# A change to a kernel

A Trainium2 kernel in raw Bass. Each change is traced through the code before it is run; then its result is given, and at the end why.

## The inputs

From the reference program:

~~~python
D_MODEL = 1024
BATCH = 1
SEQ = 256
DEPTH = 2
N_HEADS = 16
HEAD_DIM = D_MODEL // N_HEADS
ROPE_THETA = 10000.0
N_MIXERS = 2
DN_ALPHA = (2 * DEPTH) ** 0.25
DN_BETA = (8 * DEPTH) ** -0.25
LN_EPS = 1e-5
NEG = -1e30
FORCE = 1e9
NSA_KV_GROUPS = 4
NSA_HPG = N_HEADS // NSA_KV_GROUPS
NSA_KV_DIM = NSA_KV_GROUPS * HEAD_DIM
NSA_CMP_LEN = 32
NSA_CMP_STRIDE = 16
NSA_CMP_HIDDEN = 256
NSA_SEL_BLOCK = 64
NSA_SEL_TOPN = 16
NSA_WINDOW = 512
NSA_QB = 64
NSA_IN_DIM = D_MODEL + 6 * NSA_KV_DIM + 3 * N_HEADS
MOBA_BLOCK = 256
MOBA_TOPK = 3
MOBA_QB = 16
MOBA_IN_DIM = 3 * D_MODEL
N_EXPERTS = 16
N_GROUPS = 4
EXPERTS_PER_GROUP = N_EXPERTS // N_GROUPS
TOP_K = 2
D_EXPERT = 512
N_NSA_LAYERS = (DEPTH + 1) // 2
N_MOBA_LAYERS = DEPTH // 2
kernel_name = 'nsa_moba_interleaved_grouped_moe_deepnorm'
~~~

The reference program's inputs, by name, type and shape:

~~~text
x: float32 [1, 256, 1024]
nsa_w_in: float32 [1, 1024, 2608]
nsa_w_out: float32 [1, 1024, 1024]
nsa_cmp_k_w1: float32 [1, 2048, 256]
nsa_cmp_k_w2: float32 [1, 256, 64]
nsa_cmp_v_w1: float32 [1, 2048, 256]
nsa_cmp_v_w2: float32 [1, 256, 64]
nsa_cmp_k_pos: float32 [1, 32, 64]
nsa_cmp_v_pos: float32 [1, 32, 64]
moba_w_in: float32 [1, 1024, 3072]
moba_w_out: float32 [1, 1024, 1024]
router_w: float32 [1024, 16]
router_bias: float32 [16]
moe_w_gate: float32 [2, 16, 1024, 512]
moe_w_up: float32 [2, 16, 1024, 512]
moe_w_down: float32 [2, 16, 512, 1024]
ln_g: float32 [2, 2, 1024]
ln_b: float32 [2, 2, 1024]
~~~

## The kernel

This version passes the check below. Parts that the changes do not touch are left out, as marked.

~~~python
from collections import namedtuple
from contextlib import ExitStack
import numpy as np
import concourse.bass as bass
from concourse import mybir
F32 = mybir.dt.float32
F32R = mybir.dt.float32r
BF16 = mybir.dt.bfloat16
I32 = mybir.dt.int32
ALU = mybir.AluOpType
ACT = mybir.ActivationFunctionType
AX = mybir.AxisListType
P = 128
D, S = 1024, 256
T = S // P
KJ = D // P
H, DH = 16, 64
G, HPG = 4, 4
UNIT = 512
NEG = -1e30
ALPHA = 4.0 ** 0.25
EPS = 1e-5
CL, CS = 32, 16
NC = (S - CL) // CS + 1
CH = 256
E, EG = 16, 4
FE = 512
FJ = FE // P
PAIRS = E // 2
SLOTS = 64
ROUNDS = S // SLOTS
WBUF = 3
SLOT = 8
DUOS = PAIRS // 2
CONST = {}
# ... lines 36 to 41 left out
NCONST = _at
def constants():
    c = np.zeros((P, NCONST), np.float32)
    def put(name, a):
        at, n = CONST[name]
        c[:a.shape[0], at:at + n] = a.reshape(a.shape[0], n)
# ... lines 48 to 55 left out
    def rope(pos):
        ang = pos.astype(f)[:, None] * inv[None, :]
        cos, sin = np.cos(ang), np.sin(ang)
        return np.concatenate([cos, cos], 1), np.concatenate([-sin, sin], 1)
# ... lines 60 to 67 left out
    put("ccos", np.tile(cos, (G, 1)))
    put("csin", np.tile(sin, (G, 1)))
# ... lines 70 to 77 left out
def build(nc, x, consts, w_in0, w_out0, cmp_kw1, cmp_kw2, cmp_vw1, cmp_vw2, cmp_kpos, cmp_vpos,
          w_in1, w_out1, router_w, router_b, w_gate, w_up, w_down, ln_g, ln_b, out):
    ctx = ExitStack()
    with ctx:
        def sb(name, shape, dt=F32):
            return ctx.enter_context(nc.sbuf_tensor(name, shape, dt))
        def sem(name):
            return ctx.enter_context(nc.semaphore(name))
# ... lines 86 to 89 left out
        X = sb("X", [P, T, D])
# ... lines 91 to 99 left out
        rw = sb("rw", [P, KJ, E])
        identb = sb("identb", [P, P], BF16)
        causalb = sb("causalb", [P, P], BF16)
        cmaskb = sb("cmaskb", [P, T, CS], BF16)
        over = sb("over", [1, 2], I32)
        ps = ctx.enter_context(nc.psum_tensor("ps", [P, 8, 512], F32))
        def const(name):
            at, n = CONST[name]
            return cst[:, at:at + n]
        ident = const("ident")
        used = [0]
        def tiny(n):
            used[0] += n
            assert used[0] <= 832
            return small[:, used[0] - n:used[0]]
        qT = R2[:, :].rearrange("p (j t) -> p j t", j=KJ)
        OT = [R6[:, 1536 + j * S:1536 + (j + 1) * S] for j in range(6)] + [R5[:, 2560 + j * S:2560 + (j + 1) * S] for j in range(2)]
# ... lines 117 to 145 left out
        both = R4[:, D + 832:D + 896]
        Pm = wh[:, 0].rearrange("p (a e c) -> p a e c", a=T, e=4)
        GP = R4[:, 3 * FE:4 * FE].rearrange("p (a e c) -> p a e c", a=T, e=4)
# ... lines 149 to 156 left out
        mv = tiny(T * 2).rearrange("p (a s) -> p a s", a=T)
        ve = tiny(T)
        half = tiny(T)
        rstd = tiny(T)
        rb = tiny(E)
        sc = tiny(T * E).rearrange("p (a e) -> p a e", a=T)
        bs = tiny(T * E).rearrange("p (a e) -> p a e", a=T)
        cg = tiny(T * E * EG)
        ch = tiny(T * E * EG)
        rank = tiny(T * E)
        sel2 = tiny(T * E)
        gs = tiny(T * EG)
        gsel = tiny(T * EG)
        sel = tiny(T * E).rearrange("p (a e) -> p a e", a=T)
        wsum = tiny(T)
        pos = tiny(T * E).rearrange("p (a e) -> p a e", a=T)
        gate = tiny(T * E).rearrange("p (a e) -> p a e", a=T)
        slot_gate = tiny(1)
        cmax = tiny(T * H)
        csum = tiny(T * H)
        x_in, ident_in, c_in, s_in = sem("x_in"), sem("ident_in"), sem("c_in"), sem("s_in")
        landed = [[sem(f"landed{s}_{h}") for h in range(2)] for s in range(SLOT + 1)]
        w_hi, w_lo, w_used = sem("w_hi"), sem("w_lo"), sem("w_used")
        cmpw_used = sem("cmpw_used")
        bconst = sem("bconst")
        out_done = sem("out_done")
        padded, round_over = sem("padded"), sem("round_over")
        dve_step, pool_step = sem("dve_step"), sem("pool_step")
        LS = namedtuple("LS", "xt xh xt_sb proj rope_mul roped copied tr tr_copied s_done mx exp coef scaled "
                              "pt pt_sb pv ot_sb mix ln_in")
        L = LS(*(sem(n) for n in LS._fields))
        base = [LS(*[0] * len(LS._fields)),
                LS(xt=4, xh=4, xt_sb=4, proj=11, rope_mul=8, roped=8, copied=7, tr=8, tr_copied=8, s_done=16, mx=16, exp=16,
                   coef=16, scaled=16, pt=16, pt_sb=16, pv=16, ot_sb=8, mix=4, ln_in=32)]
        gates_t, gates_t_sb = sem("gates_t"), sem("gates_t_sb")
        kcvc_t, stat_done, gelu, hg_t, hgt_sb, w2_done, kc_rope, kc_add, kct, kct_sb, v_blocks = (
            sem(n) for n in "kcvc_t stat_done gelu hg_t hgt_sb w2_done kc_rope kc_add kct kct_sb v_blocks".split())
        c_scored, c_less, c_exp, c_scaled, c_t, c_t_sb = (sem(f"cmp_{n}") for n in "scored less exp scaled t t_sb".split())
        LN = namedtuple("LN", "stats rstd x_ready")
        N = LN(*(sem(f"ln_{n}") for n in LN._fields))
        def ready(k, t, w):
            return 2 * (k * T + t) + w + 1
        RT = namedtuple("RT", "xt xt_sb logits score sel pos hot table over xp xl ln_in")
        R = RT(*(sem(f"route_{n}") for n in RT._fields))
        rbase = [RT(*[0] * len(RT._fields)), RT(xt=4, xt_sb=4, logits=T, score=T, sel=T, pos=T, hot=1, table=1, over=1,
                                               xp=2 * T, xl=2 * T, ln_in=32)]
        RD = namedtuple("RD", "gate_half gate_done up_done gathered onehot gp silu h xe xa gt gsum ht ht_sb y0 y y_hi y_lo comb")
        main = RD(*(sem(f"{n}_main") for n in RD._fields))
        XD = namedtuple("XD", "w " + " ".join(RD._fields) + " shift")
        spare = [XD(*(sem(f"{n}_more{l}") for n in XD._fields)) for l in range(2)]
        NSA_COLS = [1024, 1536, 2048, 0, 512]
        ROPE0 = [2, 0]
        ROPED = [8, 8]
        LAST = [11, 12]
        U0 = [0, 7]
        OUT = [5, 6, 13, 14]
        STREAM = ([("unit", 0), ("unit", 1), ("unit", 2), ("cmp", 0), ("cmp", 1), ("unit", 3), ("unit", 4), ("unit", 5),
                   ("unit", 6)] + [("moe", n) for n in range(6 * PAIRS)] + [("unit", u) for u in range(7, 15)]
                  + [("moe", 6 * PAIRS + n) for n in range(6 * PAIRS)])
        AT = {what: c for c, what in enumerate(STREAM)}
        LASTROUND = 6 * PAIRS - 6
        EARLY = (SLOT + 1, SLOT + 2)
# ... lines 219 to 231 left out
        SLOT_OF, BEFORE = places_of_stream()
        in_halves = lambda what: what[0] != "moe" or what[1] % (6 * PAIRS) >= LASTROUND or what[1] % (6 * PAIRS) in EARLY
        def in_slot(what):
            n = SLOT_OF[AT[what]]
            return ring[:, n] if n < SLOT else extra
        def landing(what, h):
            c = AT[what]
            n = sum(1 for b in range(c + 1) if SLOT_OF[b] == SLOT_OF[c] and (h == 0 or in_halves(STREAM[b])))
            return landed[SLOT_OF[c]][h], 16 * n
        def wait_consumed(eng, what):
            kind, n = what
            if kind == "cmp":
                eng.wait_ge(cmpw_used, 1)
            elif kind == "moe":
                i, k = divmod(n, 6)
                eng.wait_ge((main.gate_done, main.up_done, main.y)[k // 2], i + 1)
            elif n in OUT:
                l, w = divmod(OUT.index(n), 2)
                eng.wait_ge(L.mix, base[l].mix + T + w + 1)
            else:
                eng.wait_ge(w_lo, chunk(n, KJ - 1) + 1)
        GATES = 5 * KJ
        chunk = lambda u, j: u * KJ + j if u < 5 else GATES + 1 + (u - 7) * KJ + j
        def wait_buffer(eng, c):
            c -= WBUF
            if c < 0:
                return
            if c == GATES:
                eng.wait_ge(L.proj, 11)
                return
            l, v, j = (0, c // KJ, c % KJ) if c < GATES else (1, (c - GATES - 1) // KJ, (c - GATES - 1) % KJ)
            if j == KJ - 1:
                eng.wait_ge(L.proj, base[l].proj + 2 * (v + 1))
            else:
                eng.wait_ge(w_used, (5 * l + v) * (KJ - 1) + j + 1)
        def ropes(l, n):
            return max(0, min(n + 1 - ROPE0[l], ROPED[l]))
        def copies(l, n):
            return min(n + 1, 6) + (n >= 10) if l == 0 else max(0, n + 1 - 8)
        ITEMS = [H, H // 2]
        def probs(m):
            t = m % T
            return (P1[m // 2 % 2] if t else P0).rearrange("p (a b k) -> p a b k", a=2, b=2)
        def heads_of(l, m):
            u = m // T
            return [u, u] if l == 0 else [2 * u, 2 * u + 1]
        def out_of(l, u, b):
            return ps[:, 6 + u % 2, 0:S] if l == 0 else ps[:, 6 + u % 2, b * S:(b + 1) * S]
        block = ctx.enter_context(nc.Block())
        @block.sync
        def _(sp):
            def unit_src(u):
                if u < 5:
                    return w_in0[:, NSA_COLS[u]:NSA_COLS[u] + UNIT]
                if u < 7:
                    return w_out0[:, (u - 5) * UNIT:(u - 4) * UNIT]
                if u < 13:
                    return w_in1[:, (u - 7) * UNIT:(u - 6) * UNIT]
                return w_out1[:, (u - 13) * UNIT:(u - 12) * UNIT]
            def slot_free(what):
                if BEFORE[AT[what]]:
                    wait_consumed(sp, BEFORE[AT[what]])
                elif SLOT_OF[AT[what]] == SLOT:
                    l = what[1] // (6 * PAIRS)
                    sp.wait_ge(L.mix, base[l].mix + 2 * T)
            def load_unit(u):
                what = ("unit", u)
                slot_free(what)
                for h in range(2):
                    sp.dma_start(in_slot(what).rearrange("p (j n) -> p j n", j=KJ)[:, 4 * h:4 * h + 4],
                                 unit_src(u).rearrange("(j p) n -> p j n", p=P)[:, 4 * h:4 * h + 4]
                                 ).then_inc(landing(what, h)[0], 16)
            def load_cmp(s, w):
                what = ("cmp", s)
                slot_free(what)
                for h in range(2):
                    m = slice(8 * h, 8 * h + 8)
                    sp.dma_start(in_slot(what).rearrange("p (m n) -> p m n", m=CL // 2)[:, m],
                                 w.rearrange("(m p) n -> p m n", p=P)[:, m]).then_inc(landing(what, h)[0], 16)
            def expert_src(l, e, k):
                one = bass.ds(e, 1) if not isinstance(e, int) else slice(e, e + 1)
                if k < 2:
                    return (w_gate, w_up)[k][l, one].rearrange("a (p j) n -> p (a j n)", p=P)
                return w_down[l, one].rearrange("a (p k) n -> p (a k n)", p=P)
            def load_expert(n):
                what = ("moe", n)
                slot_free(what)
                i, k = divmod(n, 6)
                l, i = divmod(i, PAIRS)
                sp.dma_start(in_slot(what), expert_src(l, 2 * i + k % 2, k // 2)).then_inc(landing(what, 0)[0], 16)
# ... lines 322 to 334 left out
            def load_ln(k, signal):
                l, s = k // 2, k % 2
                sp.dma_start(lnw[:, 0], ln_g[l, s:s + 1].to_broadcast([P, D])).then_inc(signal, 16)
                sp.dma_start(lnw[:, 1], ln_b[l, s:s + 1].to_broadcast([P, D])).then_inc(signal, 16)
            def spare_rounds(rd, l):
                with sp.Fori(0, ROUNDS - 1) as rho:
                    with sp.Fori(0, PAIRS) as i:
                        experts = [sp.snap(2 * i), sp.snap(2 * i + 1)]
                        sp.wait_ge(rd.gathered, sp.snap(2 * i + 2 * PAIRS * rho + 1))
                        for k in range(3):
                            for e in range(2):
                                sp.dma_start(ring[:, 2 * k + e], expert_src(l, experts[e], k)).then_inc(rd.w, 16)
                    sp.wait_ge(rd.comb, 2 * T * PAIRS * (rho + 1))
                    sp.sem_inc(round_over, 1)
            sp.dma_start(X[:, :, :], x.rearrange("(a p) c -> p a c", p=P)).then_inc(x_in, 16)
            sp.dma_start(cst[:, 0:P], consts[:, 0:P]).then_inc(ident_in, 16)
            load_unit(0)
            sp.dma_start(cst[:, P:], consts[:, P:]).then_inc(c_in, 16)
# ... lines 353 to 364 left out
            for l in range(2):
                B, C = base[l], rbase[l]
# ... lines 367 to 385 left out
                with sp.If(most > SLOTS):
                    sp.wait_ge(main.comb, 2 * T * PAIRS * (l + 1))
                    spare_rounds(spare[l], l)
            for a in range(T):
                sp.wait_ge(N.x_ready, ready(3, a, 1))
                sp.dma_start(out[a * P:(a + 1) * P, :], X[:, a]).then_inc(out_done, 16)
            sp.wait_ge(out_done, 16 * T)
        def bc(ap, axis, n):
            ap = ap.unsqueeze(axis)
            shape = list(ap.shape)
            shape[axis] = n
            return ap.to_broadcast(shape)
        V = [R4[:, 0:D].rearrange("p (a c) -> p a c", a=T), R4[:, :].rearrange("p (a c) -> p a c", a=T)]
        kT = R3[:, :].rearrange("p (j t) -> p j t", t=S)
        @block.tensor
        def _(pe):
            mm, tp = nc.tensor.matmul, nc.tensor.transpose
            def transpose_tile(a, signal, bank, wait):
                for w in range(2):
                    wait(w)
                    for jj in range(4):
                        j = 4 * w + jj
                        last = tp(ps[:, bank + w, jj * P:(jj + 1) * P], X[:, a, j * P:(j + 1) * P], ident)
                    last.then_inc(signal, 1)
            def project(l, i):
                B = base[l]
                n = 2 * i
                if n >= 4:
                    if ropes(l, n - 3):
                        pe.wait_ge(L.rope_mul, B.rope_mul + ropes(l, n - 3))
                    if copies(l, n - 3):
                        pe.wait_ge(L.copied, B.copied + copies(l, n - 3))
                for j in range(KJ):
                    c = chunk(U0[l] + i, j)
                    pe.wait_ge(w_lo, c + 1)
                    for a in range(T):
                        to, tok = ps[:, (n + a) % 4, :], slice(a * P, (a + 1) * P)
                        mm(to, xh[:, j, tok], wh[:, c % WBUF], start=(j == 0), stop=False)
                        mm(to, xh[:, j, tok], wl[:, c % WBUF], start=False, stop=False)
                        last = mm(to, xl[:, j, tok], wh[:, c % WBUF], start=False, stop=(j == KJ - 1))
                        if j == KJ - 1:
                            last.then_inc(L.proj, 1)
                    if j < KJ - 1:
                        last.then_inc(w_used, 1)
            def transpose_roped(l, r):
                B = base[l]
                pe.wait_ge(L.roped, B.roped + r + 1)
                if r >= 2:
                    pe.wait_ge(L.tr_copied, B.tr_copied + r - 1)
                elif l == 0:
                    pe.wait_ge(stat_done, 4)
                narrow = l == 0 and r < 4
                for b in range(2 if narrow else 4):
                    st = stage[r % 2]
                    last = tp(ps[:, 4 + r % 2, b * P:(b + 1) * P], st[:, b * P:(b + 1) * P], ident)
                last.then_inc(L.tr, 1)
            def scores(l, m):
                B = base[l]
                t, n = m % T, (m % T + 1) * P
                if m == 0:
                    pe.wait_ge(L.tr_copied, B.tr_copied + 8)
                    pe.wait_ge(L.copied, B.copied + copies(l, LAST[l] - 1))
                    pe.wait_ge(bconst, 3)
                if m >= 2:
                    pe.wait_ge(L.exp, B.exp + m - 1)
                half_ = [slice(64 * a, 64 * a + 64) for a in range(2)]
                to = [ps[:, 2 * t + a, 0:2 * n].rearrange("p (b k) -> p b k", b=2) for a in range(2)]
                for a in range(2):
                    mm(to[a][:, :, t * P:n], identb[:, :], bc(causalb[:, :], 1, 2), start=True, stop=False, skip_group_check=True)
                if l == 0:
                    jq = m // T
                    for a in range(2):
                        last = mm(to[a], qT[half_[a], jq, t * P:(t + 1) * P], kT[half_[a], jq // 4:jq // 4 + 3:2, 0:n],
                                  start=False, stop=True, skip_group_check=True)
                else:
                    for b, jq in enumerate(heads_of(l, m)):
                        for a in range(2):
                            last = mm(to[a][:, b], qT[half_[a], jq, t * P:(t + 1) * P], kT[half_[a], jq, 0:n],
                                      start=False, stop=True, skip_group_check=True)
                last.then_inc(L.s_done, 1)
            def transpose_probs(l, m):
                B = base[l]
                pe.wait_ge(L.scaled, B.scaled + m + 1)
                if m >= 1:
                    pe.wait_ge(L.pt_sb, B.pt_sb + m)
                p = probs(m)
                for a in range(2):
                    for b in range(2):
                        for k in range(m % T + 1):
                            at = (b * (m % T + 1) + k) * P
                            last = tp(ps[:, 4 + a, at:at + P], p[:, a, b, k * P:(k + 1) * P], ident)
                last.then_inc(L.pt, 1)
            def times_v(l, m):
                B = base[l]
# ... lines 480 to 485 left out
                for b, jq in enumerate(heads_of(l, m)):
                    for k in range(t + 1):
                        for a in range(2):
                            c = (256 * b + 64 * (2 * (jq // 4) + a)) if l == 0 else 128 * jq + 64 * a
                            last = mm(out_of(l, u, b)[64 * a:64 * a + 64, t * P:(t + 1) * P], V[l][:, k, c:c + DH],
                                      PTb[t][:, a, b, k], start=(t == 0 and b == 0), stop=False, skip_group_check=True)
                if l == 0 and t:
                    pe.wait_ge(c_t_sb, 1)
# ... lines 494 to 511 left out
            def compressed_probs_transposed():
                pe.wait_ge(c_scaled, 1)
                for u in range(2):
                    for t in range(T):
                        at = (t * 2 + u) * P
                        last = tp(ps[:, 7, u * S + t * P:u * S + (t + 1) * P], Pc[:, at:at + P], ident)
                last.then_inc(c_t, 1)
# ... lines 519 to 537 left out
            def mix_out(l, a, w, js):
                B, u = base[l], OUT[2 * l + w]
                for j in js:
                    if a == 0 and w == 0:
                        pe.wait_ge(L.ot_sb, B.ot_sb + j + 1)
                    if a == 0 and j % 4 == 0:
                        pe.wait_ge(*landing(("unit", u), j // 4))
                    last = mm(ps[:, 2 * a + w, :], OT[j][:, a * P:(a + 1) * P],
                              in_slot(("unit", u))[:, j * UNIT:(j + 1) * UNIT],
                              start=False, stop=(j == KJ - 1), skip_group_check=True)
                if j == KJ - 1:
                    last.then_inc(L.mix, 1)
            def seed(bank, a, w, stop):
                mm(ps[:, bank, :], const("alphai"), X[:, a, w * UNIT:(w + 1) * UNIT],
                   start=True, stop=stop, skip_group_check=True)
            def logits(l, a):
                pe.wait_ge(R.xt_sb, rbase[l].xt_sb + 2 * a + 2)
                for j in range(KJ):
                    last = mm(ps[:, 7 * a, 0:E], xTr[:, j, a * P:(a + 1) * P], rw[:, j, :],
                              start=(j == 0), stop=(j == KJ - 1))
                last.then_inc(R.logits, 1)
            def count_before(a):
                before, ones = const("before"), const("ones")
                if a == 0:
                    mm(ps[:, 1, 0:E], before, sel[:, 0], start=True, stop=True).then_inc(R.pos, 1)
                    return
                mm(ps[:, 7, E:2 * E], before, sel[:, 1], start=True, stop=False)
                mm(ps[:, 7, E:2 * E], ones, sel[:, 0], start=False, stop=True)
                for b in range(T):
                    last = mm(ps[0:1, 7, 2 * E:3 * E], ones[:, 0:1], sel[:, b], start=(b == 0), stop=(b == T - 1))
                last.then_inc(R.pos, 1)
            def gather_tile(bank, js, n, a):
                for at, j in enumerate(js):
                    for k in range(2):
                        last = mm(ps[:, bank, at * n:(at + 1) * n], Xp[k][:, a, j, :],
                                  Pm[:, a].rearrange("p e c -> p (e c)")[:, 0:n],
                                  start=(at == 0 and a == 0 and k == 0), stop=(a == T - 1 and k == 1), skip_group_check=True)
                return last
            def gather(rd, bank, js, n):
                for at, j in enumerate(js):
                    for a in range(T):
                        for k in range(2):
                            last = mm(ps[:, bank, at * n:(at + 1) * n], Xp[k][:, a, j, :],
                                      Pm[:, a].rearrange("p e c -> p (e c)")[:, 0:n],
                                      start=(a == 0 and k == 0), stop=(a == T - 1 and k == 1))
                last.then_inc(rd.gathered, 1)
# ... lines 584 to 596 left out
            def transpose_gates(rd, e0):
                for a in range(T):
                    last = tp(ps[:, 3, a * P:(a + 1) * P], GP[:, a, e0:e0 + 2].rearrange("p e c -> p (e c)"), ident)
                last.then_inc(rd.gt, 1)
            def transpose_hidden(rd):
                for k in range(FJ):
                    last = tp(ps[:, 0, k * P:(k + 1) * P], hid[:, k * P:(k + 1) * P], ident)
                last.then_inc(rd.ht, 1)
            def from_hidden(rd, slots, order, second=None):
                for n, (k, w) in enumerate(order):
                    if second and n == 4:
                        for to in second:
                            pe.wait_ge(*landing(to, 1))
                    for e in range(2):
                        at = (2 * k + w) * UNIT
                        last = mm(ps[64 * e:64 * e + 64, 2 + w, :], hT[:, k, 64 * e:64 * e + 64], slots[e][:, at:at + UNIT],
                                  start=(k == 0), stop=(k == FJ - 1))
                    if k == FJ - 1:
                        last.then_inc((rd.y0, rd.y)[w], 1)
            def combine(rd, b, counts, ws=range(2)):
                for w in ws:
                    pe.wait_ge(rd.y_lo, counts[w])
                    for a in range(T):
                        for k in range(2):
                            last = mm(ps[:, 4 + 2 * a + w, :], PmT[:, b, a, :], Yp[k][w],
                                      start=False, stop=(k == 1), skip_group_check=True)
                        last.then_inc(rd.comb, 1)
            def experts(l):
                rd = main
                pe.wait_ge(rd.onehot, DUOS * l + 1)
                for bank in range(4):
                    gather_tile(bank, (2 * bank, 2 * bank + 1), 4 * SLOTS, 1).then_inc(rd.gathered, 1)
                for i in range(PAIRS):
                    n, g = PAIRS * l + i, DUOS * l + i // 2
# ... lines 631 to 648 left out
                    if i == 0:
                        pe.wait_ge(R.over, rbase[l].over + 1)
                        seed(7, 1, 1, True)
                    if i:
                        combine(rd, (i - 1) % 2, (2 * n - 1, 2 * n), range(2) if more else (0,))
# ... lines 654 to 670 left out
                                    chunks[4:6])
                    if more:
                        pe.wait_ge(rd.xe, 2 * g + 2 + i % 2 + 1)
                        gather(rd, 1, (2 * part + 2, 2 * part + 3), 4 * SLOTS)
                combine(rd, 1, (2 * PAIRS * (l + 1) - 1, 2 * PAIRS * (l + 1)))
            def spare_round(rd, rho):
                with pe.Fori(0, PAIRS) as i:
                    n1 = pe.snap(i + PAIRS * rho + 1)
                    pe.wait_ge(rd.onehot, n1)
                    for half_ in range(2):
                        gather(rd, 2 + half_, range(4 * half_, 4 * half_ + 4), 2 * SLOTS)
                    pe.wait_ge(rd.xe, n1)
                    pe.wait_ge(rd.xa, n1)
                    pe.wait_ge(rd.w, 96 * n1)
                    to_hidden(0, XeT[0], 0, [ring[:, 0], ring[:, 1]], rd.gate_done)
                    to_hidden(1, XeT[0], 0, [ring[:, 2], ring[:, 3]], rd.up_done)
                    pe.wait_ge(rd.gp, n1)
                    transpose_gates(rd, 0)
                    pe.wait_ge(rd.h, n1)
                    transpose_hidden(rd)
                    pe.wait_ge(rd.gsum, n1)
                    pe.wait_ge(rd.ht_sb, n1)
                    from_hidden(rd, [ring[:, 4], ring[:, 5]], [(k, w) for w in range(2) for k in range(FJ)])
                    combine(rd, 0, (pe.snap(2 * i + 2 * PAIRS * rho + 1), pe.snap(2 * i + 2 * PAIRS * rho + 2)))
            pe.wait_ge(ident_in, 16)
            for l in range(2):
                B, C = base[l], rbase[l]
                for a in range(T):
                    transpose_tile(a, L.xt, 2 * a, (lambda w: pe.wait_ge(x_in, 16)) if l == 0 else
                                   (lambda w: pe.wait_ge(N.x_ready, ready(1, a, w))))
                pe.wait_ge(L.xt_sb, B.xt_sb + 4)
                project(l, 0)
                project(l, 1)
                if l == 0:
                    pe.wait_ge(L.copied, B.copied + 2)
                    for w in range(2):
                        for g in range(G):
                            for a in range(T):
                                blk = raw[:, a, G * w + g].rearrange("p u c -> p (u c)")
                                last = tp(ps[:, 4 + 2 * w + g // 2, (g % 2) * S + a * P:(g % 2) * S + (a + 1) * P], blk, ident)
                            if g % 2:
                                last.then_inc(kcvc_t, 1)
                    project(0, 2)
                    transpose_roped(0, 0)
                    transpose_roped(0, 1)
                    project(0, 3)
                    for w in range(2):
                        for h in range(2):
                            pe.wait_ge(*landing(("cmp", w), h))
                    pe.wait_ge(stat_done, 8)
                    for m in range(CL // 2):
                        for w in range(2):
                            last = mm(ps[64 * w:64 * w + 64, 6, 0:CH], stat_kv[w][:, m].rearrange("p g n -> p (g n)"),
                                      in_slot(("cmp", w))[:, m * CH:(m + 1) * CH], start=(m == 0), stop=(m == CL // 2 - 1))
                    last.then_inc(cmpw_used, 1)
# ... lines 726 to 737 left out
                    for xs in (xh, xl):
                        for j in range(KJ):
                            last = mm(ps[0:P, 2, 0:S], gate_w[:, j].rearrange("p k c -> p (k c)"), xs[:, j, :],
                                      start=(n == 0), stop=(n == 2 * KJ - 1))
                            n += 1
# ... lines 743 to 745 left out
                    for k in range(2):
                        mm(ps[0:64, 6, 0:DH], hgT[:, k, 0:64], w2[:, 0, k, :], start=(k == 0), stop=(k == 1))
                    for u in range(2):
                        for k in range(2):
                            last = mm(ps[:, 6, (1 + u) * DH:(2 + u) * DH], vcols[:, k, u],
                                      w2[:, 1, k, :], start=(k == 0), stop=(k == 1))
                    last.then_inc(w2_done, 1)
                    pe.wait_ge(gates_t_sb, 1)
                    for a in range(T):
                        last = mm(ps[:, 2, S + a * 64:S + a * 64 + 3 * H], gate_T[:, a * P:(a + 1) * P], both[:, 0:3 * H],
                                  start=(a == 0), stop=True, skip_group_check=True)
                    last.then_inc(L.proj, 1)
                    transpose_roped(0, 6)
                    transpose_roped(0, 7)
                    pe.wait_ge(kc_add, 1)
                    tp(ps[:, 7, 256:320], kcr[0:64, :], ident[0:64, 0:64]).then_inc(kct, 1)
                else:
                    for r in range(0, 8, 2):
                        transpose_roped(1, r)
                        transpose_roped(1, r + 1)
                        project(1, 2 + r // 2)
                attention(l)
                mix_out(l, 0, 0, range(6, KJ))
                mix_out(l, 0, 1, range(KJ))
                mix_out(l, 1, 0, range(KJ))
                transpose_tile(0, R.xt, 4, lambda w: pe.wait_ge(N.x_ready, ready(2 * l, 0, w)))
                mix_out(l, 1, 1, range(0, 4))
                logits(l, 0)
                mix_out(l, 1, 1, range(4, KJ))
                pe.wait_ge(R.sel, C.sel + 1)
                count_before(0)
                for w in range(2):
                    seed(4 + w, 0, w, True)
                transpose_tile(1, R.xt, 6, lambda w: pe.wait_ge(N.x_ready, ready(2 * l, 1, w)))
                logits(l, 1)
                pe.wait_ge(R.hot, C.hot + 1)
                pe.wait_ge(R.xl, C.xl + 2)
                for bank in range(4):
                    gather_tile(bank, (2 * bank, 2 * bank + 1), 4 * SLOTS, 0)
                seed(6, 1, 0, True)
                pe.wait_ge(R.sel, C.sel + 2)
                count_before(1)
                pe.wait_ge(R.xl, C.xl + 2 * T)
                experts(l)
                pe.wait_ge(R.over, C.over + 1)
                most = pe.value_load(over[0:1, 0:1], min_val=0, max_val=S)
                with pe.If(most > SLOTS):
                    with pe.Fori(0, ROUNDS - 1) as rho:
                        spare_round(spare[l], rho)
        @block.scalar
        def _(act):
            copy = nc.scalar.copy
            def transposed(dst, a, signal, at, done):
                act.wait_ge(signal, at + 2 * a + 1)
                copy(dst[:, 0:4, a * P:(a + 1) * P], ps[:, 4 + 2 * a, :].rearrange("p (j t) -> p j t", j=4)).then_inc(done, 1)
            def split_hi(u, j):
                c = chunk(u, j)
                if j % 4 == 0:
                    act.wait_ge(*landing(("unit", u), j // 4))
                wait_buffer(act, c)
                copy(wh[:, c % WBUF], in_slot(("unit", u))[:, j * UNIT:(j + 1) * UNIT]).then_inc(w_hi, 1)
            def tr_copy(l, r):
                B = base[l]
                act.wait_ge(L.tr, B.tr + r + 1)
                a = r % 2
                if l == 0 and r < 4:
                    dst, n = kT[:, 2 * (r // 2):2 * (r // 2) + 2, a * P:(a + 1) * P], 2
                elif l == 0:
                    dst, n = qT[:, 4 * (r // 2 - 2):4 * (r // 2 - 1), a * P:(a + 1) * P], 4
                else:
                    d = qT if r < 4 else kT
                    dst, n = d[:, 4 * (r // 2 % 2):4 * (r // 2 % 2) + 4, a * P:(a + 1) * P], 4
                copy(dst, ps[:, 4 + r % 2, 0:n * P].rearrange("p (b t) -> p b t", b=n)).then_inc(L.tr_copied, 1)
            def copy_rows(rd, xe, bank, js, n):
                copy(xe[:, js.start:js.stop, 0:n], ps[:, bank, :].rearrange("p (j c) -> p j c", c=n)).then_inc(rd.xa, 1)
            def silu(rd):
                nc.scalar.activation(sg, ps[:, 0, :], ACT.Silu).then_inc(rd.silu, 1)
            def scale_y(rd, w):
                nc.scalar.activation(Yp[0][w], ps[:, 2 + w, :], ACT.Copy, scale=slot_gate).then_inc(rd.y_hi, 1)
# ... lines 825 to 842 left out
            def spare_round(rd, rho):
                with act.Fori(0, PAIRS) as i:
                    n1 = act.snap(i + PAIRS * rho + 1)
                    act.wait_ge(rd.gathered, 2 * n1)
                    copy_rows(rd, XeT[0], 3, range(4, 8), 2 * SLOTS)
                    act.wait_ge(rd.gate_done, n1)
                    silu(rd)
                    act.wait_ge(rd.gsum, n1)
                    act.wait_ge(rd.y0, n1)
                    scale_y(rd, 0)
                    act.wait_ge(rd.y, n1)
                    scale_y(rd, 1)
            for l in range(2):
                B, C = base[l], rbase[l]
# ... lines 857 to 861 left out
                if l == 0:
                    for i in range(5):
                        for j in range(KJ):
                            split_hi(i, j)
                            if i == 1 and j in (1, 3):
                                n = j // 2
                                act.wait_ge(L.proj, B.proj + n + 1)
                                copy(raw[:, n], bc(ps[:, n, :].rearrange("p (g c) -> p g c", g=2 * G), 2, 2)).then_inc(L.copied, 1)
                            if i == 4 and j == 6:
                                act.wait_ge(cmpw_used, 1)
# ... lines 872 to 887 left out
                    for k in range(2):
                        copy(vcols[:, k].rearrange("p u (i c) -> p u i c", i=4),
                             bc(ps[:, 7, k * P + 64:(k + 1) * P].rearrange("p (u c) -> p u c", u=2), 2, 4)).then_inc(hgt_sb, 1)
                    act.wait_ge(gates_t, 1)
                    copy(gate_T, ps[:, 2, 0:S]).then_inc(gates_t_sb, 1)
# ... lines 893 to 900 left out
                    def values(c):
                        act.wait_ge(L.proj, B.proj + 9 + c)
                        copy(V[1][:, c % 2, (c // 2) * UNIT:(c // 2 + 1) * UNIT], ps[:, c % 4, :]).then_inc(L.copied, 1)
# ... lines 904 to 929 left out
                def rows_hi(a, w):
                    c = slice(64 * w, 64 * w + 64)
                    act.wait_ge(N.x_ready, ready(2 * l, a, w))
                    copy(Xp[0][:, a, :, c], X[:, a].rearrange("p (c j) -> p j c", j=KJ)[:, :, c]).then_inc(R.xp, 1)
# ... lines 934 to 949 left out
        def _(pool):
            tt = nc.gpsimd.tensor_tensor
            steps = [0]
            def step(ins):
                steps[0] += 1
                ins.then_inc(pool_step, 1)
                pool.wait_ge(pool_step, steps[0])
            def weigh(rd, e0, n):
                return tt(GP[:, :, 0:n], Pm[:, :, 0:n], bc(gate[:, :, e0], 3, SLOTS), ALU.mult).then_inc(rd.gp, 1)
            def experts(l):
                rd = main
                for g in range(DUOS):
                    n = DUOS * l + g
                    pool.wait_ge(rd.onehot, n + 1)
                    if g:
                        pool.wait_ge(rd.gt, 2 * n)
                    weigh(rd, slice(4 * g, 4 * g + 4), 4)
            def spare_round(rd, rho):
                with pool.Fori(0, PAIRS) as i:
                    pool.wait_ge(rd.onehot, pool.snap(i + PAIRS * rho + 1))
                    weigh(rd, bass.ds(2 * i, 2), 2)
# ... lines 971 to 974 left out
            for l in range(2):
                B, C = base[l], rbase[l]
# ... lines 977 to 985 left out
                for m in range(ITEMS[l]):
                    pool.wait_ge(L.coef, B.coef + m + 1)
                    tt(probs(m), probs(m), bc(coef[:, m % 3], 3, (m % T + 1) * P), ALU.mult).then_inc(L.scaled, 1)
                for k in (2 * l, 2 * l + 1):
                    for t in range(T):
# ... lines 991 to 1010 left out
        def _(dve):
# ... lines 1012 to 1014 left out
            def step(ins):
                steps[0] += 1
                ins.then_inc(dve_step, 1)
                dve.wait_ge(dve_step, steps[0])
            def transposed(dst, a, signal, at, done):
                dve.wait_ge(signal, at + 2 * a + 2)
                copy(dst[:, 4:8, a * P:(a + 1) * P], ps[:, 5 + 2 * a, :].rearrange("p (j t) -> p j t", j=4)).then_inc(done, 1)
            def mask_copies():
                dve.wait_ge(c_in, 16)
                copy(identb[:, :], ident).then_inc(bconst, 1)
                copy(causalb[:, :], const("causal")).then_inc(bconst, 1)
                copy(cmaskb[:, :, :], const("cmask").rearrange("p (t k) -> p t k", t=T)).then_inc(bconst, 1)
            def split_x(l, a):
                for w in range(2):
                    n = 2 * a + w
                    dve.wait_ge(L.xh, base[l].xh + n + 1)
                    j, t = slice(4 * w, 4 * w + 4), slice(a * P, (a + 1) * P)
                    tt(xl[:, j, t], ps[:, n, :].rearrange("p (j t) -> p j t", j=4), xh[:, j, t], ALU.subtract).then_inc(L.xt_sb, 1)
            def split_lo(u, j):
                c = chunk(u, j)
                dve.wait_ge(w_hi, c + 1)
                tt(wl[:, c % WBUF], in_slot(("unit", u))[:, j * UNIT:(j + 1) * UNIT], wh[:, c % WBUF], ALU.subtract).then_inc(w_lo, 1)
            def windows(w, gp):
                dve.wait_ge(s_in, 112)
                dve.wait_ge(kcvc_t, 2 * w + gp + 1)
                for par in range(2):
                    h = slice(64 * par, 64 * par + 64)
                    src = ps[h, 4 + 2 * w + gp, :].rearrange("p (g n m) -> p g n m", g=2, m=2 * 8)
                    for half_ in range(2):
                        s4 = src[:, :, half_:half_ + NC, par:16:2]
                        d4 = stat_kv[w][h, 8 * half_:8 * half_ + 8, 2 * gp:2 * gp + 2, 0:NC].rearrange("p m g n -> p g n m")
                        pp = bc(bc(posT[h, w, 8 * half_:8 * half_ + 8], 1, NC), 1, 2)
                        last = tt(d4, s4, pp, ALU.add)
                    last.then_inc(stat_done, 1)
            def rope(l, r):
                B = base[l]
# ... lines 1051 to 1066 left out
            def rope_mul(src, to, to_b, cos, sin):
                def like(v, m):
                    for n in src.shape[1:-1]:
                        v = v.unsqueeze(1)
                    return v.to_broadcast(list(src.shape[:-1]) + [m])
                tt(to, src, like(cos, DH), ALU.mult)
                tt(to_b[..., 0:32], src[..., 32:64], like(sin[:, 0:32], 32), ALU.mult)
                return tt(to_b[..., 32:64], src[..., 0:32], like(sin[:, 32:64], 32), ALU.mult)
            def attention_max(l, m):
                B = base[l]
                dve.wait_ge(L.s_done, B.s_done + m + 1)
                k = (m % T + 1) * P
                nc.vector.tensor_reduce(nmax[:, m % 2], ps[:, 2 * (m % T):2 * (m % T) + 2, 0:2 * k].rearrange("p a (b k) -> p a b k", b=2),
                                        AX.X, ALU.max, negate=True).then_inc(L.mx, 1)
            def compressed_less_max():
                dve.wait_ge(c_scored, 1)
                scores_ = ps[:, 6:8, 0:T * P].rearrange("p a (k n) -> p a k n", n=CS)
                pairs = lambda v: v.rearrange("p (k a) -> p a k", a=2)
                step(nc.vector.tensor_reduce(pairs(cmax), scores_, AX.X, ALU.max, negate=True))
                tt(Pc.rearrange("p (k a n) -> p a k n", a=2, n=CS), scores_, bc(pairs(cmax), 3, CS), ALU.add
                   ).then_inc(c_less, 1)
            def compressed_scale():
                dve.wait_ge(c_exp, 1)
                p3 = Pc.rearrange("p (h n) -> p h n", n=CS)
                step(nc.vector.tensor_reduce(csum, p3, AX.X, ALU.add))
                step(nc.vector.reciprocal(csum, csum))
                for t in range(T):
                    c = csum[:, t * H:(t + 1) * H].rearrange("p (u i a) -> p u i a", u=2, a=2)
                    last = tt(c, c, gates[:, t, 0:H].rearrange("p (u a i) -> p u i a", u=2, a=2), ALU.mult)
                step(last)
                tt(p3, p3, bc(csum, 2, CS), ALU.mult).then_inc(c_scaled, 1)
            def compressed_copy():
                dve.wait_ge(c_t, 1)
                copy(PTc, ps[:, 7, :].rearrange("p (u t) -> p u t", u=2)).then_inc(c_t_sb, 1)
            def coefficients(l, m):
                B = base[l]
# ... lines 1103 to 1112 left out
                last.then_inc(L.coef, 1)
            def half_stats(t, w, bank, signal, n):
                dve.wait_ge(signal, n)
                return nc.vector.bn_stats(bst[:, t, w, :], ps[:, bank + w, :])
            def layer_norm(k, t, bank, ln_in, ln_n):
                step(nc.vector.bn_aggr(mv[:, t], bst[:, t].rearrange("p w s -> p (w s)")))
                ts(ve[:, t:t + 1], mv[:, t, 1:2], EPS, None, ALU.add).then_inc(N.stats, 1)
# ... lines 1120 to 1133 left out
            def ranks(v, n, out_):
                c1 = cg[:, 0:n * EG * EG].rearrange("p (g i j) -> p g i j", i=EG, j=EG)
                low = bc(const("lower").rearrange("p (i j) -> p i j", i=EG), 1, n)
                step(tt(c1, bc(v, 2, EG), bc(v, 3, EG), ALU.subtract))
                step(tt(c1, c1, low, ALU.is_gt))
                step(nc.vector.tensor_reduce(out_, c1, AX.X, ALU.add))
            def choose(C, a):
                dve.wait_ge(R.score, C.score + a + 1)
                step(tt(bs[:, a], sc[:, a], rb, ALU.add))
                groups = lambda v: v.rearrange("p (g e) -> p g e", e=EG)
                b3, r3, s3, c3 = groups(bs[:, a]), groups(rank[:, 0:E]), groups(sel2[:, 0:E]), groups(ch[:, 0:E])
                ranks(b3, EG, r3)
                ts(s3, r3, 1.5, None, ALU.is_lt)
                step(stt(c3, r3, 1.5, b3, ALU.is_lt, ALU.mult))
                step(nc.vector.tensor_reduce(gs[:, 0:EG], c3, AX.X, ALU.add))
                ranks(gs[:, 0:EG].unsqueeze(1), 1, gsel[:, 0:EG].unsqueeze(1))
                stt(groups(sel[:, a]), bc(gsel[:, 0:EG], 2, EG), 0.5, s3, ALU.is_lt, ALU.mult).then_inc(R.sel, 1)
            def gate_values(C, a):
                dve.wait_ge(R.sel, C.sel + a + 1)
                w = ch[:, 0:E]
                step(tt(w, sc[:, a], sel[:, a], ALU.mult))
                step(nc.vector.tensor_reduce(wsum[:, a:a + 1], w, AX.X, ALU.add))
                step(nc.vector.reciprocal(wsum[:, a:a + 1], wsum[:, a:a + 1]))
                return ts(gate[:, a], w, wsum[:, a:a + 1], None, ALU.mult)
            def places(C, a):
                dve.wait_ge(R.pos, C.pos + a + 1)
                step(stt(pos[:, a], ps[:, 1, 0:E] if a == 0 else ps[:, 7, E:2 * E], 1.0, sel[:, a], ALU.add, ALU.mult))
            def one_hot_tile(a):
                return tt(Pm[:, a, 0:4], bc(const("slot"), 1, 4), bc(pos[:, a, 0:4], 2, SLOTS), ALU.is_equal)
            def one_hot(rd, e0, n):
                return tt(Pm[:, :, 0:n], bc(bc(const("slot"), 1, n), 1, T), bc(pos[:, :, e0], 3, SLOTS), ALU.is_equal
                          ).then_inc(rd.onehot, 1)
            def copy_rows(rd, xe, bank, js, n):
                copy(xe[:, js.start:js.stop, 0:n], ps[:, bank, :].rearrange("p (j c) -> p j c", c=n)).then_inc(rd.xe, 1)
            def hidden(rd):
                by_row = lambda v: v.rearrange("p (c k) -> p k c", k=FJ)
                tt(hid.rearrange("p (k c) -> p k c", k=FJ), by_row(sg), by_row(ps[:, 1, :]), ALU.mult).then_inc(rd.h, 1)
            def copy_hidden(rd):
                copy(hT, ps[:, 0, :].rearrange("p (k c) -> p k c", k=FJ)).then_inc(rd.ht_sb, 1)
            def slot_tables(rd, b):
                gt = ps[:, 3, 0:T * P]
                ts(PmT[:, b], gt.rearrange("p (a c) -> p a c", a=T), 0.0, None, ALU.is_gt)
                nc.vector.tensor_reduce(slot_gate, gt, AX.X, ALU.add).then_inc(rd.gsum, 1)
            def rest_y(rd, w):
                stt(Yp[1][w], ps[:, 2 + w, :], slot_gate, Yp[0][w], ALU.mult, ALU.subtract).then_inc(rd.y_lo, 1)
# ... lines 1179 to 1198 left out
                        part = 2 * (i % 2)
                        dve.wait_ge(rd.gathered, 4 * g + 4 + part + 1)
                        copy_rows(rd, XeT[(i // 2 + 1) % 2], 1, range(2 * part, 2 * part + 2), 4 * SLOTS)
                    for w in range(2):
                        dve.wait_ge(rd.y_hi, 2 * n + w + 1)
                        rest_y(rd, w)
            def spare_round(rd, rho):
                ts(pos, pos, float(-SLOTS), None, ALU.add).then_inc(rd.shift, 1)
                with dve.Fori(0, PAIRS) as i:
                    n1 = dve.snap(i + PAIRS * rho + 1)
                    dve.wait_ge(rd.shift, rho + 1)
                    one_hot(rd, bass.ds(2 * i, 2), 2)
                    dve.wait_ge(rd.gathered, 2 * n1)
                    copy_rows(rd, XeT[0], 2, range(0, 4), 2 * SLOTS)
                    dve.wait_ge(rd.silu, n1)
                    dve.wait_ge(rd.up_done, n1)
                    hidden(rd)
                    dve.wait_ge(rd.ht, n1)
                    copy_hidden(rd)
                    dve.wait_ge(rd.gt, n1)
                    slot_tables(rd, 0)
                    for w in range(2):
                        dve.wait_ge(rd.y_hi, dve.snap(2 * i + 2 * PAIRS * rho + w + 1))
                        rest_y(rd, w)
            for l in range(2):
                B, C = base[l], rbase[l]
                if l == 0:
                    for a in range(T):
                        split_x(0, a)
                    for i in range(5):
                        for j in range(KJ):
                            if i == 1 and j == 0:
                                mask_copies()
                            split_lo(i, j)
                            if i >= 2 and j in (2, 5):
                                rope(0, 2 * (i - 2) + j // 5)
                            if i in (2, 3) and j in (3, 6):
                                windows(i - 2, j // 6)
                    dve.wait_ge(w_hi, GATES + 1)
                    nc.vector.memset(gate_w[:, :, :, 3 * H:64].bitcast(F32), 0.0)
                    tt(both, ident[:, 0:64], ident[:, 64:128], ALU.add)
                    tt(gate_w[:, :, 1, 0:3 * H], wgt[:, :, :], gate_w[:, :, 0, 0:3 * H], ALU.subtract).then_inc(w_lo, 1)
                    for r in (6, 7):
                        rope(0, r)
                    dve.wait_ge(w2_done, 1)
                    n = 64
                    rope_mul(ps[0:n, 6, 0:DH], kca[0:n, :], kcb[0:n, :], const("ccos")[0:n, :], const("csin")[0:n, :]
                             ).then_inc(kc_rope, 1)
                    for a in range(2):
# ... lines 1248 to 1297 left out
                one_hot_tile(1).then_inc(main.onehot, 1)
                nc.vector.tensor_reduce(over[0:1, 0:1], ps[0:1, 7, 2 * E:3 * E], AX.X, ALU.max).then_inc(R.over, 1)
                experts(l)
                most = dve.value_load(over[0:1, 0:1], min_val=0, max_val=S)
# ... lines 1302 to 1317 left out
def kernel(**inputs):
# ... lines 1319 to 1335 left out
    for name, v in arrays.items():
        v = np.ascontiguousarray(v)
        feed[f"in_{name}"] = v
        args.append(nc.dram_tensor(f"in_{name}", v.shape, mybir.dt.from_np(v.dtype), kind="ExternalInput").ap())
    args.append(nc.dram_tensor("out", (S, D), F32, kind="ExternalOutput").ap())
# ... lines 1341 to 1344 left out
~~~

## The check

Each version is built for the chip and then run in the instruction-level simulator with its race detector on. The run must end, and the outputs must be finite and agree with the reference within bounds. A version can fail by a data race, a semaphore race, a deadlock, NaN or inf, wrong values, a read of memory that it has not written, or a refusal by the build. The simulator fills memory that was never written with NaN and refuses most reads of bytes that still belong to an earlier tile.

## Change 1, to the kernel above

~~~diff
--- before.py
+++ after.py
@@ -178,7 +178,7 @@
         landed = [[sem(f"landed{s}_{h}") for h in range(2)] for s in range(SLOT + 1)]
         w_hi, w_lo, w_used = sem("w_hi"), sem("w_lo"), sem("w_used")
         cmpw_used = sem("cmpw_used")
-        bconst = sem("bconst")
+        bconst, blank = sem("bconst"), sem("blank")
         out_done = sem("out_done")
         padded, round_over = sem("padded"), sem("round_over")
         dve_step, pool_step = sem("dve_step"), sem("pool_step")
@@ -407,6 +407,9 @@
                         j = 4 * w + jj
                         last = tp(ps[:, bank + w, jj * P:(jj + 1) * P], X[:, a, j * P:(j + 1) * P], ident)
                     last.then_inc(signal, 1)
+            def keep_warm(bank, n):
+                for _ in range(n):
+                    mm(ps[:, bank, :], identb[:, :], bc(causalb[:, :], 1, 4), start=True, stop=True, skip_group_check=True)
             def project(l, i):
                 B = base[l]
                 n = 2 * i
@@ -692,12 +695,16 @@
                     pe.wait_ge(rd.ht_sb, n1)
                     from_hidden(rd, [ring[:, 4], ring[:, 5]], [(k, w) for w in range(2) for k in range(FJ)])
                     combine(rd, 0, (pe.snap(2 * i + 2 * PAIRS * rho + 1), pe.snap(2 * i + 2 * PAIRS * rho + 2)))
-            pe.wait_ge(ident_in, 16)
+            pe.wait_ge(blank, 2)
             for l in range(2):
                 B, C = base[l], rbase[l]
+                keep_warm(4 if l == 0 else 1, 10 if l == 0 else 14)
+                if l == 0:
+                    pe.wait_ge(ident_in, 16)
                 for a in range(T):
                     transpose_tile(a, L.xt, 2 * a, (lambda w: pe.wait_ge(x_in, 16)) if l == 0 else
                                    (lambda w: pe.wait_ge(N.x_ready, ready(1, a, w))))
+                    keep_warm(4, 7)
                 pe.wait_ge(L.xt_sb, B.xt_sb + 4)
                 project(l, 0)
                 project(l, 1)
@@ -776,7 +783,9 @@
                 count_before(0)
                 for w in range(2):
                     seed(4 + w, 0, w, True)
+                keep_warm(6, 5)
                 transpose_tile(1, R.xt, 6, lambda w: pe.wait_ge(N.x_ready, ready(2 * l, 1, w)))
+                keep_warm(0, 3)
                 logits(l, 1)
                 pe.wait_ge(R.hot, C.hot + 1)
                 pe.wait_ge(R.xl, C.xl + 2)
@@ -1220,6 +1229,8 @@
                     for w in range(2):
                         dve.wait_ge(rd.y_hi, dve.snap(2 * i + 2 * PAIRS * rho + w + 1))
                         rest_y(rd, w)
+            nc.vector.memset(identb[:, :], 0.0).then_inc(blank, 1)
+            nc.vector.memset(causalb[:, :], 0.0).then_inc(blank, 1)
             for l in range(2):
                 B, C = base[l], rbase[l]
                 if l == 0:
~~~

### Trace

1. Hunks in order.
 - `blank` joins `bconst` as a new semaphore.
 - `keep_warm(bank, n)` is new: n matmuls with stationary `identb`, moving `bc(causalb,1,4)`, output all of `ps[:, bank, :]`.
 - At PE start, `ident_in` becomes `wait_ge(blank, 2)`. `keep_warm(4,10)` (l=0) or `keep_warm(1,14)` (l=1) opens each layer, `ident_in` follows for l=0, and `keep_warm(4,7)` follows each `transpose_tile`.
 - Before and after `transpose_tile(1, R.xt, 6)` come `keep_warm(6,5)` and `keep_warm(0,3)`.
 - DVE memsets `identb` and `causalb` to 0, each adding 1 to `blank`.

2. Does PE read the bf16 tables before anyone writes them? Two memsets raise `blank` to 1 and 2, and the first PE wait is for 2. Each increment sits on its memset, so it fires at completion. The tables are their own tensors, `sb("identb"...)` and `sb("causalb"...)`, with no DMA writing them. Nothing printed makes DVE wait before the memsets, and the memsets wait on nothing. `blank` is never cleared and is waited once. The reads are initialised.

3. Does `mask_copies` overwrite the tables while PE still reads the zeros? For l=0 the reads are 10, then 7 after tile 0, then 7 after tile 1. `mask_copies` waits on `c_in` alone, which says nothing about PE. DVE reaches it at i=1, j=0, after `split_lo(0,7)`, which waited for `w_hi` 8. ACT's eighth `split_hi` has c=7; `wait_buffer` gives c=4, v=0, j=4, so `w_used >= 5`. PE raises `w_used` to 5 at j=4 of `project(0,0)`, which is behind all 24 warm matmuls in the same stream. The Trainium skill's TensorE page states that MATMULs start and complete in program order, so that increment covers the earlier reads. The chain is PE warm reads, `w_used` 5, `w_hi` 8, DVE copy. A weaker chain through `L.xt` would miss the last seven; this one does not.

4. Is the DVE memset ordered against the later DVE copy of the same bytes? PE waited for both memsets before everything in step 3's chain, so they are complete by then. Layer 1 and the routing section read the final tables. PE has waited `bconst` 3 at m=0 of `scores`, and no later writer is printed.

5. Operands: `identb` [128,128] bf16 stationary, moving [128,4,128] with a zero step in the middle, 512 columns, output 512 fp32, one bank. `scores` already issues the same pair with a count of 2. The difference is that there the output is also three-dimensional, while here it is [128,512] against [128,4,128]. Element counts agree at 512. Whether the builder compares dimensions one by one is not settled by a printed line, and the verdict does not rest on it. The bf16 memsets are into SBUF and legal. The semaphore total is 148 before and 149 now, under the 256 on the core, of which some are reserved.

6. Bank 4, l=0. The first 10 precede any reader. The two groups of 7 come around transposes that write banks 0,1 and 2,3; ACT and DVE read those banks in `split_x` and its partner, not bank 4. The next users of bank 4 are PE transposes after the projections, the same engine writing later. No collision here.

7. Bank 1, l=1: `keep_warm(1,14)` runs before any `x_ready` wait, right behind `experts(0)`. Could DVE still be in `hidden` or `copy_rows` on bank 1? The last `combine` waits `y_lo` for 15 and 16 (n=7: 2·8−1 and 2·8). The sixteenth `rest_y` is the last DVE work of pair 7; `copy_rows` from bank 1 stands before `rest_y` in its iteration, and `hidden` must precede it since y comes from the hidden values. VectorE is strict FIFO. ACT's last step is the `scale_y` that `rest_y` awaits through `y_hi`. So bank 1 is quiet. Spare rounds end in `combine` with the same waits. The layer norm that runs meanwhile reads the combined output in banks 4 to 7, which bank 1 avoids.

8. Bank 4, l=1: here the bank held tile 0's combined sum, 4+2a+w with a=0, w=0. The seven matmuls follow `transpose_tile(0)`, whose lambda waited `ready(1,0,0)` and `ready(1,0,1)`, that is 5 and 6. Those say tile 0's normalised X is written, which requires bank 4 to have been read. `layer_norm` is partly left out, but the transposes themselves read X after this signal. Tile 1's data is in banks 6 and 7, untouched. After tile 1 the bank is still free, and `transpose_roped(1,0)` later overwrites it.

9. Bank 6, `keep_warm(6,5)`: it precedes the tile 1 `x_ready` wait. Tile 1's pre-norm sum lies in banks 2·1+w = 2,3, not 6. The prior contents of bank 6 are attention outputs for even u (0,2,4,6), and the printed `mix_out` call waits `ot_sb` for j=6,7; counts up to 8 mean all were copied. The seeds just before go to 4 and 5, so no live accumulation is lost. Then `transpose_tile(1,...,6)` rewrites all 512 columns of bank 6, and `seed(6,1,0,True)` comes later with start.

10. Bank 0, `keep_warm(0,3)`: tile 0's `logits` were in `ps[:,0,0:E]`. Was the score read before being overwritten? PE had waited `R.sel >= C.sel + 1` before `count_before(0)`; `choose(C,0)` waits `R.score` 1 before producing `sel`, so the bank 0 read is finished. The count of tile 0 is in bank 1 (`places` reads `ps[:,1,0:E]`), still possibly live, and not touched. Tile 1 `logits` go to bank 7. Hence no live value in bank 0.

11. Do new `has_written` bits or leftover −1e30 values leak? Warm matmuls have start=True and leave all bits set. `gather_tile(0,...)` starts with at==0, a==0, k==0, clearing the whole bank over four quadrants, and its second part then overwrites clear columns. Products are finite: 1·−1e30 plus 0·−1e30, and 0·0 earlier. The PSUM page's rule on two open groups does not bite, as no group is open in bank 4, 1, 6 or 0 at those points.

12. Moved wait: `ident_in` still stands before the first `transpose_tile` of l=0, the first PE read of `cst`. DVE's memsets stand before its first wait, so PE cannot stall on `blank`, and no cycle arises. The new PE work holds back nothing that feeds it.

13. Weighing: no fault was found. The riskiest access is the warm read of `identb`/`causalb` against `mask_copies`; `eng.wait_ge(w_used, (5 * l + v) * (KJ - 1) + j + 1)` closes it. Next is bank 1 at layer 1, closed by the final `y_lo` wait. What remains is the builder's view of a [128,512] output against a [128,4,128] operand, and left-out lines of `layer_norm` and `experts`. The forecast is that the version will pass.

Verdict before the run: it passes the check (chance of passing: 88 in 100).

### Result

The version passed the check. It also gave the right result on a Trainium2 chip.

## Why change 1 passed

A near version failed with a data race:

~~~text
PsumBankConflict: PSUM bank conflict (core 0): Activation READ(ps) and the earlier PE WRITE(ps) both use PSUM bank 6, partitions 0-31, and nothing orders them: the earlier instruction is PE instruction #752 and engine Activation is only synchronized with PE instructions through #745.
Prior Instruction I-1394 :  PE Matmult out=[dt.float32@ps_set+3072:[[4096, 128], [1, 512]]] in=[dt.bfloat16@causalb_set:[[128, 128], [0, 4], [1, 128]], dt.bfloat16@identb_set:[[128, 128], [1, 128]]] start_tensor_calc=True stop_tensor_calc=True tile_size=(128, 128) tile_position=(0, 0) 
[cut]
~~~

From that version to this one:

~~~diff
--- before.py
+++ after.py
@@ -786,5 +786,5 @@
                 keep_warm(6, 5)
                 transpose_tile(1, R.xt, 6, lambda w: pe.wait_ge(N.x_ready, ready(2 * l, 1, w)))
-                keep_warm(6, 3)
+                keep_warm(0, 3)
                 logits(l, 1)
                 pe.wait_ge(R.hot, C.hot + 1)
~~~

The tightest place is just after `transpose_tile(1, R.xt, 6, ...)`. It fills banks 6 and 7, and each half raises `R.xt`. ACT's `transposed`, with a=1, waits for `at + 2 * a + 1` and copies from `ps[:, 4 + 2 * a, :]`, which is bank 6. PE waits for `R.xt_sb` at tile 1's count only inside `logits(l, 1)`, after the warm matmuls. A warm matmul into bank 6 here is therefore ordered with ACT's copy in neither direction.

The near version did exactly that with `keep_warm(6, 3)`. Its message names bank 6, an Activation READ, and an earlier PE Matmult reading `causalb` and `identb`. Activation was synchronized with PE only through #745, while the writer is #752. The read is likely this `transposed` copy; the message as cut does not print it.

`keep_warm(0, 3)` is the line that keeps it right. Bank 0 last held tile 0's logits. PE waited `R.sel` at `C.sel + 1` before `count_before(0)`, and `choose` waits `R.score` before producing `sel`. The code gives this order. The PSUM page gives the rule: two engines must not touch one bank and quadrant at the same time.

The trace in hindsight. The forecast was right. Step 10 decided it: `R.sel` and `R.score` close bank 0. It never named ACT's bank 6 copy as the reason another bank is needed.

Step 5 is false: "148 before and 149 now". The printed semaphores come to 147 before and 148 now.

Step 9 is false for layer 1: "even u (0,2,4,6)". There `ITEMS` gives 8 items, so u runs 0 to 3 and even u is 0 and 2.

Steps 7 and 8 rested partly on the left-out lines of `experts` and `layer_norm`. The result settles step 5's doubt about the builder accepting a [128,512] output with a [128,4,128] operand. The chip run gave the right result too.

To carry over. When filler matmuls are added after a transpose whose completion another engine waits for, list which engine copies each bank just written, and check that PE has waited for that copy before the filler writes the same bank. Otherwise the filler needs a bank whose last reader an earlier PE wait already covers.
